# A change to a kernel

A Trainium2 kernel in raw Bass. Each change is traced through the code before it is run; then its result is given, and at the end why.

## The inputs

From the reference program:

~~~python
D_MODEL = 1024
BATCH = 1
SEQ = 128
DEPTH = 2
DEC_BATCH = 1
DEC_SEQ = 512
PAST_LEN = 128
GRID_W = 64
HEAD_DIM = 64
A_HEADS = 6
A_KV = 2
A_GRP = A_HEADS // A_KV
C_HEADS = 6
C_KV = 2
C_GRP = C_HEADS // C_KV
B_GROUPS = 4
B_GROUP_CH = 64
B_WIDTH = B_GROUPS * B_GROUP_CH
A_Q = A_HEADS * HEAD_DIM
A_KVW = A_KV * HEAD_DIM
C_Q = C_HEADS * HEAD_DIM
C_KVW = C_KV * HEAD_DIM
N_BRANCH = 3
WINDOW = 128
BLOCK = 128
CHUNK = 128
N_EXPERTS = 16
EXPERT_FF = 1024
CAP_FACTOR = 2
ROPE_THETA = 10000.0
ROPE_FREQS = HEAD_DIM // 4
EPS = 1e-6
SPLIT_SIZES = (A_Q, A_KVW, A_KVW, B_WIDTH, B_WIDTH, C_Q, C_KVW, C_KVW, N_BRANCH * D_MODEL)
SPLIT_IDX = tuple(int(i) for i in np.cumsum(SPLIT_SIZES)[:-1])
IN_WIDTH = sum(SPLIT_SIZES)
kernel_name = 'hybrid_diffusion_prefix_step'
_drawn_inputs = setup_inputs
def setup_inputs(seed: int = 0) -> dict:
    key = jax.random.key(seed)
    ks = iter(jax.random.split(key, 40))
    def nrm(shape, scale=1.0):
        return jax.random.normal(next(ks), shape, jnp.float32) * scale
    def gain(shape):
        return 1.0 + nrm(shape, 0.02)
    D, E, F = D_MODEL, N_EXPERTS, EXPERT_FF
    return {
        'x_prompt': nrm((BATCH, SEQ, D)),
        'x_sample': nrm((DEC_BATCH, DEC_SEQ, D)),
        'cache_a_k': nrm((DEC_BATCH, DEPTH, PAST_LEN, A_KV, HEAD_DIM)),
        'cache_a_v': nrm((DEC_BATCH, DEPTH, PAST_LEN, A_KV, HEAD_DIM)),
        'cache_c_k': nrm((DEC_BATCH, DEPTH, PAST_LEN, C_KV, HEAD_DIM)),
        'cache_c_v': nrm((DEC_BATCH, DEPTH, PAST_LEN, C_KV, HEAD_DIM)),
        'c': nrm((DEC_BATCH, D)),
        'c_ctx': nrm((D,)),
        'norm1_g': gain((DEPTH, D)),
        'w_mod': nrm((DEPTH, D, 6 * D), 0.5 * D ** -0.5),
        'b_mod': nrm((DEPTH, 6 * D), 0.01),
        'w_in': nrm((DEPTH, D, IN_WIDTH), D ** -0.5),
        'a_q_norm': gain((DEPTH, HEAD_DIM)),
        'a_k_norm': gain((DEPTH, HEAD_DIM)),
        'a_sink': nrm((DEPTH, A_HEADS), 0.5),
        'b_v_norm': gain((DEPTH, B_WIDTH)),
        'b_ws': nrm((DEPTH, B_GROUPS, CHUNK, CHUNK), CHUNK ** -0.5),
        'b_bs': gain((DEPTH, B_GROUPS, CHUNK)),
        'c_q_norm': gain((DEPTH, HEAD_DIM)),
        'c_k_norm': gain((DEPTH, HEAD_DIM)),
        'w_a_o': nrm((DEPTH, A_Q, D), A_Q ** -0.5),
        'w_b_o': nrm((DEPTH, B_WIDTH, D), B_WIDTH ** -0.5),
        'w_c_o': nrm((DEPTH, C_Q, D), C_Q ** -0.5),
        'w_out': nrm((DEPTH, D, D), D ** -0.5),
        'norm2_g': gain((DEPTH, D)),
        'w_router': nrm((DEPTH, D, E), D ** -0.5),
        'b_router': nrm((DEPTH, E), 0.01),
        'w_gate': nrm((DEPTH, E, D, F), D ** -0.5),
        'w_up': nrm((DEPTH, E, D, F), D ** -0.5),
        'w_down': nrm((DEPTH, E, F, D), F ** -0.5),
    }
def setup_inputs(seed=0):
    import zlib
    import numpy as np
    out = dict(_drawn_inputs(seed))
    spreads = {}
    factors = {'cache_a_k': 5.161,
     'cache_a_v': 4.39,
     'cache_c_k': 7.808,
     'cache_c_v': 7.114,
     'norm1_g': 2.931,
     'b_mod': 3.751,
     'a_q_norm': 8.0,
     'a_k_norm': 2.729,
     'a_sink': 8.0,
     'b_v_norm': 8.0,
     'b_bs': 8.0,
     'c_q_norm': 8.0,
     'c_k_norm': 2.906,
     'norm2_g': 6.106,
     'b_router': 8.0}
    for name, (base, spread) in spreads.items():
        noise = np.random.default_rng([zlib.crc32(name.encode()), seed]).standard_normal(out[name].shape)
        drawn = base * np.exp(spread * noise) if base else spread * noise
        out[name] = jnp.asarray(drawn.astype(out[name].dtype))
    for name, factor in factors.items():
        out[name] = (out[name] * factor).astype(out[name].dtype)
    return out
~~~

## The kernel

This version passes the check below. Parts that the changes do not touch are left out, as marked.

~~~python
from contextlib import ExitStack
import concourse.bass as bass
from concourse import mybir
D = 1024
KB = D // 128
NS = 4
NT = NS + 1
N = 128 * NT
DEPTH = 2
HD = 64
E = 16
CS, CP = 64, 16
CT = CS + CP
UB = 4
UNITS_E = 12 * E
AHEAD = 3
ERING = 5
FFC = 6
EPS = 1e-6
SCALE = HD ** -0.5
PARTS = [("gate", 0), ("up", 0)] + [p for e in range(E - 1) for p in (("gate", e + 1), ("down", e), ("up", e + 1))] + \
    [("down", E - 1)]
PART_NO = {p: i for i, p in enumerate(PARTS)}
TURNS_E = [("x", 0)] + [t for p in PARTS for t in ({"gate": [("x", 1)] if p[1] == 0 else [("h", p[1] - 1)],
                                                   "down": [("x", p[1] + 2)] if p[1] + 2 < E else [],
                                                   "up": []}[p[0]])] + [("h", E - 1)]
TURN_E = {t: i for i, t in enumerate(TURNS_E)}
TE = len(TURNS_E)
TURN_AT = {PART_NO[("gate", 0)]: ("x", 1)}
TURN_AT |= {PART_NO[("gate", e + 1)]: ("h", e) for e in range(E - 1)}
TURN_AT |= {PART_NO[("down", e)]: ("x", e + 2) for e in range(E - 2)}
QU, GV, WO = 7, 12, 4
WU = QU + GV + WO
NK = (2, 3, 3)
MC, MR = 8, 16
MODS = MC + MR
UNITS = 16
def unit(u):
    p, kv = divmod(u, 2)
    bi, item = divmod(p, 4)
    return 1 - bi, kv, item, 3 if item == 3 else 4, [4] if item == 3 else [0, 1, 2, 3, 5]
def span(u, b):
    br, kv, item, nt, blocks = unit(u)
    if item == 3 or br == 1 or b == 5:
        return 0, nt
    return max(b - 1, 0), min(b + 2, NS)
def score_steps(u):
    br, kv, item, nt, blocks = unit(u)
    return 1 if item == 3 else (5 if br else 4)
def weave(main, fill):
    out, k = [], 0
    for i, m in enumerate(main):
        out.append(m)
        while k < len(fill) and (k + 1) * len(main) <= (i + 1) * len(fill):
            out += fill[k]
            k += 1
    return out + [t for f in fill[k:] for t in f]
def attention(units):
    def first(u):
        return [("qt", u)] + [("s", u, i) for i in range(score_steps(u))]
    def second(u):
        blocks = unit(u)[4]
        out = []
        for i in range(len(blocks) + 1):
            if i < len(blocks):
                out.append(("st", u, blocks[i]))
            if i:
                out.append(("pv", u, blocks[i - 1]))
        return out
    out, late = first(units[0]) + [("mt", units[0])], []
    for i, u in enumerate(units):
        more = i + 1 < len(units)
        nxt = first(units[i + 1]) if more else []
        own = second(u)
        k = max(len(own) - 3, 1)
        out += weave(own[:k], [[t] for t in late + nxt]) + own[k:-1]
        if more:
            out.append(("mt", units[i + 1]))
        out += [own[-1], ("nm", u)]
        late = [("nt", u // 2)] if u % 2 else []
    return out + late
def steps(l):
    mods = [(l, j) for j in range(MC, MODS)] + ([(l + 1, j) for j in range(MC)] if l + 1 < DEPTH else [])
    pending = []
    def mod():
        if pending:
            return [("ms", *pending.pop())]
        if mods:
            pending.append(mods.pop(0))
            return [("mp", *pending[0])]
        return []
    def part(wu, *parts):
        return [("w", wu, i) for i in parts] if wu < WU else []
    s = []
    if l:
        s += part(0, 0, 1, 2, 3) + part(1, 0, 1, 2, 3)
    s += [("x", 0), ("x", 1), ("x", 2)]
    if l == 0:
        s += [("cond",), ("sq", 0), ("sq", 1)]
        for j in range(MC):
            s.append(("mp", l, j))
            if j:
                s.append(("ms", l, j - 1))
        s += [("ms", l, MC - 1)] + part(0, 0, 1, 2, 3)
    else:
        for i in range(8):
            s += mod()
        s += [("sq", 0), ("sq", 1)]
    s.append(("ht", 0))
    for t in range(NT):
        if t + 3 < NT:
            s.append(("x", t + 3))
        if t + 2 < NT:
            s.append(("sq", t + 2))
        if t + 1 < NT:
            s.append(("ht", t + 1))
        s.append(("q", 0, t))
        if l == 0 and t:
            s += part(1, t - 1)
    s.append(("tab",))
    for t in range(NT):
# ... lines 122 to 168 left out
    def gates(v0, v1, extra=()):
        extra, out = list(extra), []
        for v in range(v0, v1):
            for i in range(4):
                k = [("g", v, i // 2, i % 2)] + mod()
                if i >= 2:
                    k += part(QU + v + 1, 2 * i - 3)
                k.append(("p", v, i // 2, i % 2))
                if i in (1, 2):
                    k += part(QU + v + 1, 2 * i - 2)
                if i == 2 and v + 1 < GV:
                    k.append(("wo", v + 1))
                if extra:
                    k.append(extra.pop(0))
                out.append(k)
        return out
    f += gates(0, 4, [("na", 0, t) for t in range(NT)])
    s += weave(c, f)
    s.append(("kv", 1))
    f = gates(4, 8)
    a = attention(range(8, 16))
    for t in (("kt", 0, 0), ("kt", 0, 1), a.pop(0)):
        s.append(t)
        s += f.pop(0)
    s += weave(a, f)
    s += [("kv", 0), ("xb",), ("rf",)]
    for i, t in enumerate(t for k in gates(8, 12) for t in k):
        s.append(t)
        if i == 9:
            s.append(("rg",))
        if t[0] == "p" and t[3] == 1:
            s.append(("md", 2 * (t[1] % 4) + t[2]))
    s.append(("g1",))
    for w in range(2):
        for t in range(NT):
            s.append(("o", w, t))
            if t:
                s += part(QU + GV + w + 1, t - 1)
            if w == 0 and t:
                s += part(WU - 1, t - 1)
# ... lines 209 to 219 left out
STEPS = [steps(l) for l in range(DEPTH)]
ALL = [(l, *s) for l in range(DEPTH) for s in STEPS[l]]
def number(kinds):
    return {k: i for i, k in enumerate(k for k in ALL if k[1] in kinds)}
FG = number(("mp", "ms", "q", "g", "p", "o"))
def emptied_by_act(k):
    return k[1] in ("mp", "g") or k[1] == "q" and k[3] % 2 == 0
FA = {k: i for i, k in enumerate(k for k in FG if emptied_by_act(k))}
FD = {k: i for i, k in enumerate(k for k in FG if not emptied_by_act(k))}
FG_AT = list(FG)
TN = number(("ws", "kt", "qt", "mt", "nt", "sv", "ob"))
TN_AT = list(TN)
TA = {k: i for i, k in enumerate(k for k in TN if k[1] != "sv")}
TD = {k: i for i, k in enumerate(k for k in TN if k[1] in ("kt", "qt", "nt", "sv", "ob"))}
SN = number(("s",))
STN = number(("st",))
PVN = number(("pv",))
MO = number(("mp",))
MS_ROW = {k: i for i, k in enumerate(k for k in ALL if k[1] == "ms" and k[3] >= MC)}
GN = number(("g",))
PN = number(("p",))
MDN = number(("md",))
NSN = number(("ns",))
ON = number(("o",))
WN = number(("w",))
RN = number(("sq", "nr", "bn", "x1"))
def w_last(l, wu):
    if wu < QU:
        return FG[l, "q", wu, NT - 1]
    if wu < QU + GV:
        return FG[l, "g", wu - QU, 1, 1]
    return FG[l, "o", wu - QU - GV, NT - 1]
def w_slot(l, wu):
    return 2 if wu == WU - 1 else (l * (WU - 1) + wu) % 2
def w_before(l, wu):
    if wu == WU - 1:
        return FG[l, "p", GV - 1, 1, 1]
    if wu >= 2:
        return w_last(l, wu - 2)
    return w_last(l - 1, WU - 3 + wu) if l else None
def q_cols(u):
    return [("c", 0), ("c", 256), ("b", 256), ("b", 0), ("v", 0), ("a", 0), ("a", 256)][u]
EARLY = 5
def early(k):
    return k[0] == 0 and k[1] == "mp" and k[2] == 0 and k[3] < MC
MSLOT = [k for k in MO if not early(k)]
MSN = {k: i for i, k in enumerate(MSLOT)}
E_SLOT_N = [len(range(s, E * FFC, ERING)) for s in range(ERING)]
def w_part(k):
    return k[1] == "w" and k[3] == 0
def released(k):
    l, kind = k[:2]
    first = FG[0, "mp", 0, MC - 1 - EARLY] if l == 0 else -1
    if kind == "w":
        b = w_before(l, k[2])
        return first if b is None or l and k[2] < 2 else b
    if kind == "mp":
        if early(k):
            return FG[0, "mp", 0, k[3] - EARLY] if k[3] >= EARLY else -1
        return FG[MSLOT[MSN[k] - 1]] if MSN[k] else first
    if kind == "wo":
        return FG[l, "p", k[2] - 2, 1, 1] if k[2] >= 2 else first
    return FG[l, "q", 0, NT - 1]
LOADS = [sorted([k for k in ALL if k[0] == l and (k[1] in ("mp", "wo") or w_part(k))] + [(l, "vgain")], key=released)
         for l in range(DEPTH)]
def build(nc, A, outs, scratch):
    f32 = mybir.dt.float32
    f32r = mybir.dt.float32r
    u32 = mybir.dt.uint32
    ALU = mybir.AluOpType
    ACT = mybir.ActivationFunctionType
    AX = mybir.AxisListType
    y_prompt, y_sample, new_a_k, new_a_v, new_c_k, new_c_v = outs
    xs_d, xn_d, g_d, graw_d = scratch
    ctx = ExitStack()
    with ctx:
        def sem(name):
            return ctx.enter_context(nc.semaphore(name))
        end = [(nc.sbuf_base + 31) // 32 * 32]
        def place(name, at, shape, dt=f32):
            t = nc.alloc_sbuf_tensor_at(name, shape, dt, offset=int(at))
            return t
        def small(name, shape, dt=f32):
            n = 4
            for d in shape[1:]:
                n *= d
            at = end[0]
            end[0] += (n + 31) // 32 * 32
            return place(name, at, shape, dt)
        ident = small("ident", [128, 128])
        identr = small("identr", [128, 128], f32r)
# ... lines 311 to 341 left out
        K = 1024
# ... lines 343 to 361 left out
        WR = [place(f"WR{i}", w_at[i], [128, KB, 256]) for i in range(3)]
        WL = [place(f"WL{i}", w_at[i], [128, KB, 256], f32r) for i in range(3)]
        WH = [place(f"WH{i}", (z_hi, z_hi + 8 * K, z_yc + 8 * K)[i], [128, KB, 256], f32r) for i in range(3)]
        MW = place("MW", z_ring + 16 * K, [128, KB, 256])
        MWE = place("MWE", z_ht, [128, EARLY, KB, 256])
        WOR = place("WOR", z_wo, [128, 2, 3, 256])
        WOL = place("WOL", z_wo, [128, 2, 3, 256], f32r)
        WOH = place("WOH", z_wo + 6 * K, [128, 2, 3, 256], f32r)
        HTH = place("HTH", z_ht, [128, KB, N], f32r)
        HTL = place("HTL", z_ht + 20 * K, [128, KB, N], f32r)
        MG = place("MG", z_mg, [128, KB, N])
        YB = place("YB", z_mg, [128, NT, 512])
        TB = place("TB", z_mg + 10 * K, [128, 2, 4, NT, HD])
        SQA = place("SQA", z_mg, [128, 2, 512])
        TMA = place("TMA", z_gs + 2560, [128, 512])
        YC = place("YC", z_yc, [128, NT, 512])
        YA = place("YA", z_ya, [128, NT, 512])
        OBH = place("OBH", z_ob, [128, 2, N], f32r)
        OBL = place("OBL", z_ob + 5 * K, [128, 2, N], f32r)
        OCH = place("OCH", z_oc, [128, 3, N], f32r)
        OCL = place("OCL", z_oc + 7680, [128, 3, N], f32r)
        OAH = place("OAH", z_yc, [128, 3, N], f32r)
        OAL = place("OAL", z_yc + 7680, [128, 3, N], f32r)
        VS = place("VS", z_vs, [128, 2, NT + 1, 2, HD + 1])
# ... lines 386 to 389 left out
        P = place("P", z_p, [128, 3, 512])
        NP = place("NP", z_np, [128, NS, 128])
        MX = place("MX", z_mt, [128, 2, NS, 66], f32r)
        GS = place("GS", z_gs, [128, 2, 320])
        GT = place("GT", z_gs + 2560, [128, 320])
        XS = [place(f"XS{i}", z_oc + 4 * K * i, [128, D]) for i in range(3)]
        XN = [place(f"XN{i}", z_oc + 12 * K + 4 * K * i, [128, D]) for i in range(2)]
        HM = [place(f"HM{i}", (z_oc + 20 * K, z_qs)[i], [128, D]) for i in range(2)]
        SQC = place("SQC", z_p, [128, 2, 512])
        TMC = place("TMC", z_p + 4 * K, [128, 512])
        JUNK = place("JUNK", z_p, [128, D])
        ROPE = place("ROPE", z_ks, [128, 2, NT, HD])
        GAIN = place("GAIN", z_ks + 2560, [128, 4, HD])
        WSR = place("WSR", z_ks + 4 * K, [128, 4, 128])
        WST = place("WST", z_oc + 8 * K, [128, 4, 128])
        VGAIN = place("VGAIN", z_oc + 10 * K, [128, 256])
        SQB = place("SQB", z_oc + 3 * K, [128, NT * 256])
# ... lines 407 to 409 left out
        MTH = place("MTH", z_oc, [128, KB, N], f32r)
        MTL = place("MTL", z_oc + 20 * K, [128, KB, N], f32r)
# ... lines 412 to 415 left out
        XM = [place(f"XM{i}", z_ht + 20 * K + 4 * K * i, [128, D]) for i in range(2)]
        JUNK2 = place("JUNK2", z_ht + 28 * K, [128, D])
        G1 = place("G1", z_ht + 32 * K, [128, 2, D])
        UPD = place("UPD", z_wo, [128, 2, 256])
# ... lines 420 to 430 left out
        ER = [place(f"ER{i}", e_at[i], [128, 4, D]) for i in range(ERING)]
# ... lines 432 to 437 left out
        hh = place("hh", z_m + 23 * K, [CT, D])
        sil = place("sil", z_m + 27 * K, [CT, D])
        osc = place("osc", z_m + 31 * K, [CT, 2, D])
        g2bc = place("g2bc", z_m + 39 * K, [CT, D])
        assert z_m + 43 * K <= z_mg and z_oc + 64 * K <= z_end + 2048
        ps = ctx.enter_context(nc.psum_tensor("ps", [128, 8, 512], f32))
        w_in = [sem(f"w_in{i}") for i in range(3)]
        m_in = sem("m_in")
        early_in = [sem(f"early_in{i}") for i in range(EARLY)]
        wo_in = [sem(f"wo_in{i}") for i in range(2)]
        e_in = [sem(f"e_in{i}") for i in range(ERING)]
        x_in = [sem(f"x_in{i}") for i in range(3)]
        cond_in = sem("cond_in")
        col_in = sem("col_in")
        par_in = sem("par_in")
        PARS = 11
        const_ready = sem("const_ready")
        cond_silu = sem("cond_silu")
        cond_done = sem("cond_done")
        cond_ready = sem("cond_ready")
        fg_done = sem("fg_done")
        f_act = sem("f_act")
        f_dve = sem("f_dve")
        t_done = sem("t_done")
        t_act = sem("t_act")
        t_dve = sem("t_dve")
        row_saved = sem("row_saved")
        mod_ready = sem("mod_ready")
        sq_done = sem("sq_done")
        xn_ready = sem("xn_ready")
        hq_done = sem("hq_done")
# ... lines 469 to 528 left out
        ADDED = [0, 16 * E, 16 * E + 32 * E]
        def rows_in(l, t):
            if l:
                return xs_d[128 * t:128 * t + 128]
            return A["x_sample"][0, 128 * t:128 * t + 128] if t < NS else A["x_prompt"][0]
        def rows_out(l, t):
            if l < DEPTH - 1:
                return xs_d[128 * t:128 * t + 128]
            return y_sample[0, 128 * t:128 * t + 128] if t < NS else y_prompt[0]
        def w_filled(eng, l, wu):
            n = l + 1 if wu == WU - 1 else (l * (WU - 1) + wu) // 2 + 1
            eng.wait_ge(w_in[w_slot(l, wu)], 16 * n)
        def w_free(eng, l, wu):
            b = w_before(l, wu)
            if b is not None:
                eng.wait_ge(fg_done, b + 1)
        def raw_of(n):
            m = n // 2
            return m % ERING, m // ERING, ER[m % ERING][:, 2 * (n % 2):2 * (n % 2) + 2]
        def pair(v):
            return ("B", "C", "A")[v // 4]
        def turned_out(tok, low):
            if tok[0] == "ob":
                o, i = (OBH, OBL)[low], tok[1]
                if i < 2:
                    return o[:, i, 0:512], ps[:, 5]
                return o[:, 0:2, 512:640], ps[:, 5, 0:256].rearrange("p (g n) -> p g n", g=2)
            bi, item = divmod(tok[1], 4)
            o = ((OCH, OCL), (OAH, OAL))[bi][low]
            if item < 3:
                return o[:, item, 0:512], ps[:, 5]
            return o[:, 0:3, 512:640], ps[:, 5, 0:384].rearrange("p (g n) -> p g n", g=3)
        block = ctx.enter_context(nc.Block())
        @block.sync
        def _(sp):
            sp.dma_start(condrow[0:KB], A["c"][0].rearrange("(k p) -> k p", p=128)).then_inc(cond_in, 16)
            sp.dma_start(condrow[KB:2 * KB], A["c_ctx"].rearrange("(k p) -> k p", p=128)).then_inc(cond_in, 16)
            for l in range(DEPTH):
                def load(k):
                    if k[1] == "mp":
                        _, _, lm, j = k
                        src = A["w_mod"][lm, j].rearrange("p (k n) -> p k n", k=KB)
                        if early(k):
                            if j >= EARLY:
                                sp.wait_ge(fg_done, FG[0, "mp", 0, j - EARLY] + 1)
                            sp.dma_start(MWE[:, j % EARLY], src).then_inc(early_in[j % EARLY], 16)
                        else:
                            n = MSN[k]
                            if n:
                                sp.wait_ge(fg_done, FG[MSLOT[n - 1]] + 1)
                            sp.dma_start(MW[:, :, :], src).then_inc(m_in, 16)
                    elif k[1] == "w":
                        wu = k[2]
                        w_free(sp, l, wu)
                        if l and wu < 2:
                            sp.wait_ge(lo_ready, l * UNITS_E)
                        sp.dma_start(WR[w_slot(l, wu)][:, :, :],
                                     A["w_in_out"][l, wu].rearrange("p (k n) -> p k n", k=KB)
                                     ).then_inc(w_in[w_slot(l, wu)], 16)
                    elif k[1] == "vgain":
                        sp.wait_ge(hq_done, l * 4 * NT + 2 * NT)
                        par(VGAIN[:, :], A["b_v_norm"][l:l + 1].to_broadcast([128, 256]))
                    else:
                        v = k[2]
                        nk = NK[v // 4]
                        if v >= 2:
                            sp.wait_ge(fg_done, FG[l, "p", v - 2, 1, 1] + 1)
                        elif l:
                            sp.wait_ge(added, ADDED[l])
                        sp.dma_start(WOR[:, v % 2, 0:nk], A[f"w_o_{pair(v).lower()}"][l, v % 4].rearrange(
                            "p (k n) -> p k n", k=nk)).then_inc(wo_in[v % 2], 16)
                def par(dst, src):
                    sp.dma_start(dst, src).then_inc(par_in, 16)
                ahead = 2 if l else 0
                for k in LOADS[l][:ahead]:
                    load(k)
                if l:
                    sp.wait_ge(added, ADDED[l])
                if l == 0:
                    for k in LOADS[l][:EARLY]:
                        load(k)
                    ahead = EARLY
                    for d in range(DEPTH):
                        sp.dma_start(bcol[:, d], A["b_col"][d]).then_inc(col_in, 16)
                        sp.dma_start(ncol[:, d], A["n_col"][d]).then_inc(col_in, 16)
                par(ROPE[:, :, :, :], A["rope"])
                par(GAIN.rearrange("p a d -> p (a d)"), A["qk_gain"][l:l + 1].to_broadcast([128, 4 * HD]))
                par(WSR[:, :, :], A["b_ws"][l].rearrange("g p q -> p g q"))
                par(sink[:, :], A["a_sink"][l:l + 1].to_broadcast([128, 6]))
                par(brt[:, :], A["b_router"][l:l + 1].to_broadcast([128, E]))
                par(bs[:, :], A["b_bs"][l])
                par(ckraw[:, :, :], A["cache_k"][l])
                par(wr[:, :, :], A["w_router"][l].rearrange("(k p) n -> p k n", p=128))
                for br in range(2):
                    par(VS[:, br, NT, :, 0:HD], A["cache_v"][l, :, br].rearrange("p (v d) -> p v d", v=2))
                for k in LOADS[l][ahead:]:
                    load(k)
                for m in range(E * FFC):
                    if m == 0:
                        sp.wait_ge(fg_done, w_last(l, WU - 1) + 1)
                        sp.wait_ge(md_lo, (l + 1) * KB)
                    if m == 3:
                        sp.wait_ge(x_ready, (l + 1) * WO * NT)
                    if m == 4:
                        sp.wait_ge(xm_ready, (l + 1) * NT)
                    if m >= ERING:
                        sp.wait_ge(lo_ready, l * UNITS_E + 2 * (m - ERING) + 2)
                    p, e = PARTS[m // 2]
                    w = A[f"w_{p}"]
                    sp.dma_start(ER[m % ERING][:, :, :], w[l, e, m % 2].rearrange("p (k n) -> p k n", k=4)
                                 ).then_inc(e_in[m % ERING], 16)
        @block.gpsimd
        def _(pool):
            pool.memset(ident[:, :], 0.0).then_inc(pool_step, 1)
            pool.memset(maskf[:, :, :], 0.0).then_inc(pool_step, 1)
            pool.wait_ge(pool_step, 2)
            pool.affine_select(out=ident[:, :], in_=ident[:, :], compare_op=ALU.not_equal, fill=1.0, base=0,
                               pattern=[[-1, 128]], channel_multiplier=1).then_inc(const_ready, 1)
            pool.affine_select(out=maskf[:, 0], in_=maskf[:, 0], compare_op=ALU.is_ge, fill=-1.0e30, base=0,
                               pattern=[[1, 128]], channel_multiplier=-1).then_inc(const_ready, 1)
            pool.affine_select(out=maskf[:, 1], in_=maskf[:, 1], compare_op=ALU.is_ge, fill=-1.0e30, base=0,
                               pattern=[[-1, 128]], channel_multiplier=1).then_inc(const_ready, 1)
            for l in range(DEPTH):
                for tok in STEPS[l]:
                    kind = tok[0]
                    key = (l, *tok)
                    if kind == "ms" and tok[2] >= MC:
                        pool.wait_ge(f_dve, FD[key] + 1)
                        c = 256 * (tok[2] - MC)
                        pool.dma_start(graw_d[:, c:c + 256], rowb[:, :]).then_inc(row_saved, 16)
                    elif kind == "kv":
# ... lines 660 to 686 left out
                    elif kind == "g1":
                        pool.wait_ge(g_saved, 32 * (l + 1))
                        pool.wait_ge(fg_done, FG[l, "g", GV - 1, 1, 1] + 1)
                        for s in range(2):
                            pool.dma_start(G1[:, s], g_d[s, 0:1].to_broadcast([128, D])).then_inc(g1_in, 16)
                        pool.wait_ge(md_lo, KB * (l + 1))
                        for a in range(2):
                            for s in range(2):
                                pool.dma_start(M2[:, a, s], g_d[s, 1 + a:2 + a].to_broadcast([128, D])
                                               ).then_inc(m2_in, 16)
                    elif kind == "h2":
# ... lines 698 to 705 left out
                pool.sem_inc(moe_init, 1)
                pool.dma_start(g2bc[0:CS], g_d[0, 3:4, :].to_broadcast([CS, D])).then_inc(g2_in, 16)
                pool.dma_start(g2bc[CS:CT], g_d[1, 3:4, :].to_broadcast([CP, D])).then_inc(g2_in, 16)
                for n in range(AHEAD):
                    pool.wait_ge(hi_ready, l * UNITS_E + n + 1)
# ... lines 711 to 713 left out
                def gather(e):
                    if e >= 2:
                        pool.wait_ge(te_done, l * 2 * TE + 2 * TURN_E["x", e - 2] + 2)
                    pool.indirect_dma_start(xg[:, e % 2], None, xn_d,
                                            bass.IndirectOffsetOnAxis(ap=idxs[:, e:e + 1], axis=0)
                                            ).then_inc(xg_ready[e % 2], 16)
                def add(e):
                    pool.wait_ge(out_ready, l * E + e + 1)
                    pool.wait_ge(added, ADDED[l] + 16 * (1 + l // (DEPTH - 1)) * e)
                    o = osc[:, e % 2]
                    if l < DEPTH - 1:
                        pool.indirect_dma_start(xs_d, bass.IndirectOffsetOnAxis(ap=idxs[:, e:e + 1], axis=0), o, None,
                                                compute_op=ALU.add).then_inc(added, 16)
                    else:
                        pool.indirect_dma_start(y_sample[0], bass.IndirectOffsetOnAxis(ap=idxs[0:CS, e:e + 1], axis=0),
                                                o[0:CS], None, compute_op=ALU.add).then_inc(added, 16)
                        pool.indirect_dma_start(y_prompt[0], bass.IndirectOffsetOnAxis(ap=idxp[:, e:e + 1], axis=0),
                                                o[CS:CT], None, compute_op=ALU.add).then_inc(added, 16)
# ... lines 732 to 740 left out
        def _(pe):
# ... lines 742 to 745 left out
            def bank_of(key):
                n = FG[key]
                if n >= 2:
                    b = FG_AT[n - 2]
                    if b in FA:
                        pe.wait_ge(f_act, FA[b] + 1)
                    else:
                        pe.wait_ge(f_dve, FD[b] + 1)
                return 6 + n % 2
            def t_bank(key):
                n = TN[key]
                if n:
                    b = TN_AT[n - 1]
                    if b in TD:
                        pe.wait_ge(t_dve, TD[b] + 1)
                    else:
                        pe.wait_ge(t_act, TA[b] + 1)
            def turned(srcs):
                for i, s in enumerate(srcs):
                    last = nc.tensor.transpose(ps[:, 5, 128 * i:128 * i + 128], s, ident[:, :])
                last.then_inc(t_done, 1)
            def h_turn(n, src):
                for h in range(2):
                    pe.wait_ge(hq_free[h], n)
                    for k in range(4):
                        last = nc.tensor.transpose(ps[:, 2 + h, 128 * k:128 * k + 128],
                                                   src[:, 512 * h + 128 * k:512 * h + 128 * k + 128], ident[:, :])
                    last.then_inc(hq_done, 1)
            for l in range(DEPTH):
                for tok in STEPS[l]:
                    kind = tok[0]
                    key = (l, *tok)
                    if kind == "mp":
                        _, lm, j = tok
                        if early(key):
# ... lines 781 to 791 left out
                    elif kind == "ms":
                        _, lm, j = tok
                        pe.wait_ge(f_act, FA[l, "mp", lm, j] + 1)
                        bank = bank_of(key)
                        src = part[:, MO[l, "mp", lm, j] % 2]
                        if j < MC:
                            for c in range(2):
                                last = nc.tensor.matmul(ps[:, bank, 2 * c:2 * c + 2], src[:, 128 * c:128 * c + 128],
# ... lines 800 to 851 left out
                        _, w0, t = tok
                        if w0 == 0 and t == 0:
                            pe.wait_ge(md_lo, (l + 1) * KB)
                        wu = QU + GV + w0
                        bank = bank_of(key)
                        w = w_slot(l, wu)
                        c = slice(128 * t, 128 * t + 128)
                        for k in range(KB):
                            if t == 0 and k % 2 == 0:
                                pe.wait_ge(w_low, WN[l, "w", wu, k // 2] + 1)
                            for i, (a, b) in enumerate(((MTH, WH), (MTH, WL), (MTL, WH))):
                                last = nc.tensor.matmul(ps[:, bank, 0:256], a[:, k, c], b[w][:, k],
                                                        start=k == 0 and i == 0, stop=k == KB - 1 and i == 2)
                        last.then_inc(fg_done, 1)
                    elif kind == "ws":
                        pe.wait_ge(par_in, 16 * (l * PARS + PARS - 1))
                        t_bank(key)
                        turned([WSR[:, g] for g in range(4)])
                    elif kind == "kt":
                        _, br, i = tok
                        y = (YA, YC)[br]
                        if i == 0:
                            pe.wait_ge(y_ready, (2 * l + (2 - br)) * NT)
                        t_bank(key)
                        rows = [y[:, t, 384:512] for t in range(NT)] + [ckraw[:, br]]
                        turned(rows[0:4] if i == 0 else rows[4:6])
                    elif kind == "qt":
                        br, kv, item, nt, blocks = unit(tok[1])
                        y = (YA, YC)[br]
                        t_bank(key)
                        pairs = [(t, item) for t in range(nt)] if item < 3 else [(NS, g) for g in range(3)]
# ... lines 883 to 899 left out
                    elif kind == "s":
# ... lines 901 to 903 left out
                        if i == 0:
                            pe.wait_ge(t_act, TA[l, "qt", u] + 1)
                            if u % 8 == 0:
                                pe.wait_ge(t_dve, TD[l, "kt", br, 1] + 1)
# ... lines 908 to 939 left out
                        last.then_inc(s_done, 1)
                    elif kind == "mt":
                        u = tok[1]
                        nt = unit(u)[3]
# ... lines 944 to 948 left out
                        last.then_inc(t_done, 1)
                    elif kind == "st":
                        _, u, b = tok
                        br, kv, item, nt, blocks = unit(u)
                        n = STN[key]
                        if b == blocks[0]:
                            pe.wait_ge(t_dve, TD[l, "qt", u] + 1)
                            pe.wait_ge(t_act, TA[l, "mt", u] + 1)
                        pe.wait_ge(p_ready, max(n - 1, 0))
                        lo, hi = span(u, b)
# ... lines 959 to 970 left out
                        last.then_inc(st_done, 1)
                    elif kind == "pv":
                        _, u, b = tok
                        br, kv, item, nt, blocks = unit(u)
# ... lines 975 to 1066 left out
        def _(act):
            copy = lambda out, src, **kw: nc.scalar.activation(out, src, ACT.Copy, **kw)
            def root(out, src):
                nc.scalar.activation(out, src, ACT.Sqrt, bias=eps[:, :]).then_inc(rs_ready, 1)
# ... lines 1071 to 1074 left out
            for l in range(DEPTH):
                for tok in STEPS[l]:
# ... lines 1077 to 1085 left out
                    elif kind == "sq":
                        t = tok[1]
                        act.wait_ge(x_in[t % 3], 16 * (l * len(range(t % 3, NT, 3)) + t // 3 + 1))
                        nc.scalar.activation(JUNK[:, :], XS[t % 3][:, :], ACT.Square, scale=D ** -0.5,
                                             accum_out=st5[:, t:t + 1]).then_inc(sq_done, 1)
                        act.wait_ge(sq_done, l * NT + t + 1)
                        root(rs5[:, t:t + 1], st5[:, t:t + 1])
                    elif kind == "mp":
                        _, lm, j = tok
                        n = MO[key]
# ... lines 1096 to 1169 left out
                    elif kind == "kt":
                        _, br, i = tok
                        act.wait_ge(t_done, TN[key] + 1)
                        if i == 0 and br == 0:
                            act.wait_ge(st_done, STN[l, "st", 7, 4] + 1)
                        c = slice(0, 512) if i == 0 else slice(512, 768)
                        n = c.stop - c.start
                        copy(KS1[0:64, 0, c], ps[0:64, 5, 0:n])
                        copy(KS1[0:64, 1, c], ps[64:128, 5, 0:n])
                        copy(KS1[64:128, 1, c], ps[64:128, 5, 0:n]).then_inc(t_act, 1)
                    elif kind == "qt":
                        u = tok[1]
                        n = 128 * unit(u)[3]
                        half = slice(64 * (u % 2), 64 * (u % 2) + 64)
                        act.wait_ge(t_done, TN[key] + 1)
                        if u >= 2:
                            act.wait_ge(st_done, STN[l, "st", u - 2, unit(u - 2)[4][-1]] + 1)
                        copy(QS1[0:64, u % 2, 0:n], ps[half, 5, 0:n])
                        copy(QS1[64:128, u % 2, 0:n], ps[half, 5, 0:n]).then_inc(t_act, 1)
                    elif kind == "mt":
                        u = tok[1]
                        br, kv, item, nt, blocks = unit(u)
                        act.wait_ge(t_done, TN[key] + 1)
                        copy(QS2[64:65, u % 2, 0:128 * nt], ps[64:65, 5, 0:128 * nt], scale=-1.0).then_inc(t_act, 1)
                        if br == 0:
# ... lines 1195 to 1204 left out
                            last.then_inc(es_ready, 1)
                    elif kind == "st":
                        _, u, b = tok
                        n = STN[key]
# ... lines 1209 to 1256 left out
                def hi(n):
                    slot, load, raw = raw_of(n)
                    act.wait_ge(e_in[slot], 16 * (l * E_SLOT_N[slot] + load + 1))
                    if n >= UB:
                        act.wait_ge(unit_used, l * UNITS_E + n - UB + 1)
                    copy(w_hi[:, n % UB], raw).then_inc(hi_ready, 1)
                def turned_hi(kind, e):
                    i = TURN_E[kind, e]
                    dst = xT[:, e % 2] if kind == "x" else hT
                    for h in range(2):
                        act.wait_ge(te_done, l * 2 * TE + 2 * i + h + 1)
                        copy(dst[:, 0, 4 * h:4 * h + 4], ps[:, 6 + h, 0:4 * CT].rearrange("p (k n) -> p k n", k=4)
                             ).then_inc(te_hi, 1)
# ... lines 1270 to 1289 left out
        def _(dve):
            steps_ = [0]
            TT, TS, STT = nc.vector.tensor_tensor, nc.vector.tensor_scalar, nc.vector.scalar_tensor_tensor
            def mark(ins):
                steps_[0] += 1
                ins.then_inc(dve_step, 1)
            def done(behind=0):
                dve.wait_ge(dve_step, steps_[0] - behind)
            def link(ins):
                mark(ins)
                done()
# ... lines 1301 to 1310 left out
            for l in range(DEPTH):
                for tok in STEPS[l]:
# ... lines 1313 to 1321 left out
                    elif kind == "ms":
                        _, lm, j = tok
                        dve.wait_ge(fg_done, FG[key] + 1)
                        bank = 6 + FG[key] % 2
                        if j < MC:
                            dve.wait_ge(col_in, 64)
                            a, k = divmod(2 * j, KB)
                            TT(modcol[:, lm, a, k:k + 2], ps[:, bank, 0:4].rearrange("p (k s) -> p k s", s=2),
                               bcol[:, lm, 2 * j:2 * j + 2, None].to_broadcast([128, 2, 2]), ALU.add
                               ).then_inc(f_dve, 1)
                        else:
                            dve.wait_ge(row_saved, 16 * MS_ROW[key])
                            nc.vector.tensor_copy(rowb[:, :], ps[0:2, bank, 0:256]).then_inc(f_dve, 1)
                        if (lm, j) == (l + 1, MC - 1) or (lm, j) == (0, MC - 1):
                            dve.wait_ge(f_dve, FD[key] + 1)
                            STT(modcol[:, lm, 1], modcol[:, lm, 1], 1.0, ncol[:, lm, :, None].to_broadcast([128, KB, 2]),
                                ALU.add, ALU.mult).then_inc(mod_ready, 1)
                    elif kind == "w":
                        _, wu, i = tok
                        s = w_slot(l, wu)
                        c = slice(2 * i, 2 * i + 2)
                        dve.wait_ge(w_high, WN[key] + 1)
                        TT(WL[s][:, c], WR[s][:, c], WH[s][:, c].bitcast(f32), ALU.subtract).then_inc(w_low, 1)
                    elif kind == "wo":
                        v = tok[1]
                        nk = NK[v // 4]
                        dve.wait_ge(wo_high, l * GV + v + 1)
                        TT(WOL[:, v % 2, 0:nk], WOR[:, v % 2, 0:nk], WOH[:, v % 2, 0:nk].bitcast(f32), ALU.subtract
                           ).then_inc(wo_low, 1)
                    elif kind == "tab":
                        dve.wait_ge(par_in, 16 * (l * PARS + PARS - 1))
                        link(TS(sink8[:, :], sink[:, :], 1.0 / SCALE, None, ALU.mult))
                        for a in range(4):
                            TT(TB[:, 0, a], ROPE[:, 0], GAIN[:, a:a + 1].to_broadcast([128, NT, HD]), ALU.mult)
                            s5 = ROPE[:, 1].rearrange("p t (a b c) -> p t a b c", a=2, b=2)
                            o5 = TB[:, 1, a].rearrange("p t (a b c) -> p t a b c", a=2, b=2)
                            g4 = GAIN[:, a].rearrange("p (a b c) -> p a b c", a=2, b=2)
                            for b in range(2):
                                TT(o5[:, :, :, b], s5[:, :, :, b],
                                   g4[:, None, :, 1 - b].to_broadcast([128, NT, 2, 16]), ALU.mult)
                        TS(MX[:, :, :, :].rearrange("p a t n -> p (a t n)"), ROPE[:, :, :, :].rearrange(
                            "p a t n -> p (a t n)")[:, 0:2 * NS * 66], 0.0, None, ALU.mult)
                        link(nc.vector.memset(VS[:, :, :, :, HD:HD + 1], 1.0))
                    elif kind == "ht":
                        t = tok[1]
                        s = 0 if t < NS else 1
# ... lines 1368 to 1401 left out
                    elif kind == "na":
# ... lines 1403 to 1407 left out
                        yh = y.rearrange("p (h d) -> p h d", h=8)
                        link(TT(yh, yh, rs8[:, 8 * t:8 * t + 8, None].to_broadcast([128, 8, HD]), ALU.mult))
                        y5 = y.rearrange("p (h a b c) -> p h a b c", h=8, a=2, b=2)
                        t5 = tm[:, :].rearrange("p (h a b c) -> p h a b c", h=8, a=2, b=2)
                        for i, (h0, n) in enumerate(((0, 6), (6, 2))):
                            s4 = TB[:, 1, 2 * br + i, t].rearrange("p (a b c) -> p a b c", a=2, b=2)
                            for b in range(2):
                                mark(TT(t5[:, h0:h0 + n, :, b], y5[:, h0:h0 + n, :, 1 - b],
                                        s4[:, None, :, b].to_broadcast([128, n, 2, 16]), ALU.mult))
                        done()
                        for i, (h0, n) in enumerate(((0, 6), (6, 2))):
                            mark(TT(yh[:, h0:h0 + n], yh[:, h0:h0 + n],
                                    TB[:, 0, 2 * br + i, t:t + 1].to_broadcast([128, n, HD]), ALU.mult))
                        done()
                        TT(y, y, tm[:, :], ALU.add).then_inc(y_ready, 1)
                    elif kind == "bn":
                        dve.wait_ge(gelu_done, 2 * l + 2)
                        nc.vector.tensor_reduce(st4[:, :], SQB[:, :].rearrange("p (h d) -> p h d", h=4 * NT),
                                                axis=AX.X, op=ALU.add).then_inc(st4_ready, 1)
                        dve.wait_ge(par_in, 16 * (l * PARS + PARS))
                        v = YB[:, :, 256:512]
                        link(TT(v, v, VGAIN[:, None, :].to_broadcast([128, NT, 256]), ALU.mult))
                        dve.wait_ge(rs_ready, RN[key] + 1)
                        link(nc.vector.reciprocal(rs4[:, :], rs4[:, :]))
                        for t in range(NT):
                            vt = YB[:, t, 256:512].rearrange("p (g c) -> p g c", g=4)
                            last = TT(vt, vt, rs4[:, 4 * t:4 * t + 4, None].to_broadcast([128, 4, HD]), ALU.mult)
                        last.then_inc(v_ready, 1)
                    elif kind == "sv":
                        dve.wait_ge(t_done, TN[key] + 1)
                        if tok[1] == 0:
                            dve.wait_ge(v_ready, l + 1)
                        for i, t in enumerate(range(2 * tok[1], min(2 * tok[1] + 2, NT))):
                            for g in range(4):
                                u = YB[:, t, 64 * g:64 * g + 64]
# ... lines 1443 to 1445 left out
                    elif kind == "kt":
# ... lines 1447 to 1457 left out
                        TT(KS1[64:128, 1, c], ps[64:128, 5, 0:n], KS1[64:128, 1, c].bitcast(f32),
                           ALU.subtract).then_inc(t_dve, 1)
                    elif kind == "qt":
                        u = tok[1]
                        n = 128 * unit(u)[3]
# ... lines 1463 to 1466 left out
                    elif kind == "s":
# ... lines 1468 to 1479 left out
                        if i == score_steps(u) - 1:
                            dve.wait_ge(s_red, n + 1)
                            g = l * UNITS + u
                            if g >= 2:
                                dve.wait_ge(t_act, TA[list(k for k in TA if k[1] == "mt")[g - 2]] + 1)
                            out = MX[:, u % 2, 0:nt, 64]
                            if br and item < 3:
# ... lines 1487 to 1497 left out
                            dve.wait_ge(mx_ready, l * UNITS + u + 1)
                    elif kind == "nm":
                        u = tok[1]
                        br, kv, item, nt, blocks = unit(u)
                        p = u // 2
                        dve.wait_ge(pv_done, PVN[l, "pv", u, blocks[-1]] + 1)
                        o = ps[:, 4, 0:65 * nt].rearrange("p (t n) -> p t n", t=nt)
                        if br == 0:
# ... lines 1506 to 1512 left out
                        TT(NP[:, 0:nt, HD * kv:HD * kv + HD], o[:, :, 0:HD],
                           rden[:, 0:nt, None].to_broadcast([128, nt, HD]), ALU.mult).then_inc(n_ready, 1)
                    elif kind in ("nt", "ob"):
                        dve.wait_ge(t_act, TA[key] + 1)
# ... lines 1517 to 1572 left out
                dve.wait_ge(rt_done, l + 1)
                bc = lambda a: a[:, :, None].to_broadcast([128, NT, E])
                link(TT(aff[:, :, :], ps[:, 4, 0:NT * E].rearrange("p (t e) -> p t e", t=NT),
                        brt[:, None, :].to_broadcast([128, NT, E]), ALU.add))
                link(nc.vector.tensor_reduce(rmax[:, :], aff[:, :, :], axis=AX.X, op=ALU.max))
                TT(aff[:, :, :], aff[:, :, :], bc(rmax), ALU.subtract).then_inc(lg_ready, 1)
# ... lines 1579 to 1606 left out
                def lo(n):
                    dve.wait_ge(hi_ready, l * UNITS_E + n + 1)
                    TT(w_lo[:, n % UB], raw_of(n)[2], w_hi[:, n % UB].bitcast(f32), ALU.subtract).then_inc(lo_ready, 1)
                def turned_lo(kind, e):
                    i = TURN_E[kind, e]
                    dst = xT[:, e % 2] if kind == "x" else hT
                    for h in range(2):
                        dve.wait_ge(te_hi, l * 2 * TE + 2 * i + h + 1)
                        TT(dst[:, 1, 4 * h:4 * h + 4], ps[:, 6 + h, 0:4 * CT].rearrange("p (k n) -> p k n", k=4),
                           dst[:, 0, 4 * h:4 * h + 4].bitcast(f32), ALU.subtract).then_inc(te_free, 1)
# ... lines 1617 to 1634 left out
                dve.wait_ge(lo_ready, l * UNITS_E + AHEAD)
                for p in range(len(PARTS)):
                    for q in range(4):
                        n = 4 * p + q
# ... lines 1639 to 1644 left out
                    if p == PART_NO["up", E - 1]:
                        after_part(p)
                        turned_lo("h", E - 1)
                after_part(len(PARTS) - 1)
def kernel(**inputs):
    import numpy as np
# ... lines 1651 to 1653 left out
    def units(w, rows=KB):
        n = w.shape[2] // 256
        return w.reshape(DEPTH, rows, 128, n, 256).transpose(0, 3, 2, 1, 4).reshape(DEPTH, n, 128, rows * 256)
# ... lines 1657 to 1691 left out
    for k, v in a.items():
        arrays[f"in_{k}"] = np.ascontiguousarray(v)
        aps[k] = nc.dram_tensor(f"in_{k}", v.shape, f32, kind="ExternalInput").ap()
    shapes = [(1, 128, D), (1, 512, D)] + [(1, DEPTH, 128, 2, HD)] * 4
    outs = [nc.dram_tensor(f"out_{i}", s, f32, kind="ExternalOutput").ap() for i, s in enumerate(shapes)]
    scratch = [nc.dram_tensor(n, s, f32, kind="Internal").ap()
# ... lines 1698 to 1702 left out
~~~

## The check

Each version is built for the chip and then run in the instruction-level simulator with its race detector on. The run must end, and the outputs must be finite and agree with the reference within bounds. A version can fail by a data race, a semaphore race, a deadlock, NaN or inf, wrong values, a read of memory that it has not written, or a refusal by the build. The simulator fills memory that was never written with NaN and refuses most reads of bytes that still belong to an earlier tile.

## Change 1, to the kernel above

~~~diff
--- before.py
+++ after.py
@@ -55,6 +55,17 @@
             out += fill[k]
             k += 1
     return out + [t for f in fill[k:] for t in f]
+LOAD = {"st": 10, "pv": 9, "s": 6, "qt": 4, "mt": 4, "nt": 4, "nm": 0}
+def weave_by_load(main, fill):
+    total = sum(LOAD[m[0]] for m in main)
+    out, k, at = [], 0, 0
+    for m in main:
+        out.append(m)
+        at += LOAD[m[0]]
+        while k < len(fill) and (k + 1) * total <= at * len(fill) + total // 2:
+            out += fill[k]
+            k += 1
+    return out + [t for f in fill[k:] for t in f]
 def attention(units):
     def first(u):
         return [("qt", u)] + [("s", u, i) for i in range(score_steps(u))]
@@ -103,7 +114,7 @@
                 s.append(("ms", l, j - 1))
         s += [("ms", l, MC - 1)] + part(0, 0, 1, 2, 3)
     else:
-        for i in range(8):
+        for i in range(3):
             s += mod()
         s += [("sq", 0), ("sq", 1)]
     s.append(("ht", 0))
@@ -183,14 +194,14 @@
                 out.append(k)
         return out
     f += gates(0, 4, [("na", 0, t) for t in range(NT)])
-    s += weave(c, f)
+    s += weave_by_load(c, f)
     s.append(("kv", 1))
     f = gates(4, 8)
     a = attention(range(8, 16))
     for t in (("kt", 0, 0), ("kt", 0, 1), a.pop(0)):
         s.append(t)
         s += f.pop(0)
-    s += weave(a, f)
+    s += weave_by_load(a, f)
     s += [("kv", 0), ("xb",), ("rf",)]
     for i, t in enumerate(t for k in gates(8, 12) for t in k):
         s.append(t)
@@ -278,7 +289,7 @@
             return FG[0, "mp", 0, k[3] - EARLY] if k[3] >= EARLY else -1
         return FG[MSLOT[MSN[k] - 1]] if MSN[k] else first
     if kind == "wo":
-        return FG[l, "p", k[2] - 2, 1, 1] if k[2] >= 2 else first
+        return FG[l, "p", k[2] - 2, 1, 1] if k[2] >= 2 else FG[l, "mp", l, MC + 1] if l else first
     return FG[l, "q", 0, NT - 1]
 LOADS = [sorted([k for k in ALL if k[0] == l and (k[1] in ("mp", "wo") or w_part(k))] + [(l, "vgain")], key=released)
          for l in range(DEPTH)]
@@ -450,7 +461,8 @@
         cond_in = sem("cond_in")
         col_in = sem("col_in")
         par_in = sem("par_in")
-        PARS = 11
+        vg_in = sem("vg_in")
+        PARS = 10
         const_ready = sem("const_ready")
         cond_silu = sem("cond_silu")
         cond_done = sem("cond_done")
@@ -587,7 +599,7 @@
                                      ).then_inc(w_in[w_slot(l, wu)], 16)
                     elif k[1] == "vgain":
                         sp.wait_ge(hq_done, l * 4 * NT + 2 * NT)
-                        par(VGAIN[:, :], A["b_v_norm"][l:l + 1].to_broadcast([128, 256]))
+                        sp.dma_start(VGAIN[:, :], A["b_v_norm"][l:l + 1].to_broadcast([128, 256])).then_inc(vg_in, 16)
                     else:
                         v = k[2]
                         nk = NK[v // 4]
@@ -599,7 +611,7 @@
                             "p (k n) -> p k n", k=nk)).then_inc(wo_in[v % 2], 16)
                 def par(dst, src):
                     sp.dma_start(dst, src).then_inc(par_in, 16)
-                ahead = 2 if l else 0
+                ahead = 4 if l else 0
                 for k in LOADS[l][:ahead]:
                     load(k)
                 if l:
@@ -864,7 +876,7 @@
                                                         start=k == 0 and i == 0, stop=k == KB - 1 and i == 2)
                         last.then_inc(fg_done, 1)
                     elif kind == "ws":
-                        pe.wait_ge(par_in, 16 * (l * PARS + PARS - 1))
+                        pe.wait_ge(par_in, 16 * (l * PARS + PARS))
                         t_bank(key)
                         turned([WSR[:, g] for g in range(4)])
                     elif kind == "kt":
@@ -1349,7 +1361,7 @@
                         TT(WOL[:, v % 2, 0:nk], WOR[:, v % 2, 0:nk], WOH[:, v % 2, 0:nk].bitcast(f32), ALU.subtract
                            ).then_inc(wo_low, 1)
                     elif kind == "tab":
-                        dve.wait_ge(par_in, 16 * (l * PARS + PARS - 1))
+                        dve.wait_ge(par_in, 16 * (l * PARS + PARS))
                         link(TS(sink8[:, :], sink[:, :], 1.0 / SCALE, None, ALU.mult))
                         for a in range(4):
                             TT(TB[:, 0, a], ROPE[:, 0], GAIN[:, a:a + 1].to_broadcast([128, NT, HD]), ALU.mult)
@@ -1424,7 +1436,7 @@
                         dve.wait_ge(gelu_done, 2 * l + 2)
                         nc.vector.tensor_reduce(st4[:, :], SQB[:, :].rearrange("p (h d) -> p h d", h=4 * NT),
                                                 axis=AX.X, op=ALU.add).then_inc(st4_ready, 1)
-                        dve.wait_ge(par_in, 16 * (l * PARS + PARS))
+                        dve.wait_ge(vg_in, 16 * (l + 1))
                         v = YB[:, :, 256:512]
                         link(TT(v, v, VGAIN[:, None, :].to_broadcast([128, NT, 256]), ALU.mult))
                         dve.wait_ge(rs_ready, RN[key] + 1)
~~~

### Trace

1. The hunks in order.
- `LOAD` and `weave_by_load` are added; the two big interleavings (`c` with gates 0-3, `a` with gates 4-7) use them.
- Layer 1 issues 3 `mod()` calls before `("sq", 0)`, formerly 8.
- `released` gives `wo` 0 and 1 of layer 1 the value `FG[1,"mp",1,9]`, formerly -1.
- A semaphore `vg_in` is added and `PARS` becomes 10; `VGAIN` increments `vg_in`.
- `ahead` for layer 1 goes from 2 to 4.
- `ws` and `tab` wait for `16 * (l * PARS + PARS)`; `bn` waits for `vg_in` at `16 * (l + 1)`.

2. Does `LOAD[m[0]]` find every key? `attention` emits `qt`, `s`, `mt`, `st`, `pv`, `nm` and `nt`, all present. For `a`, `a.pop(0)` removes only `("qt", 8)`, so no lookup fails. The lines that form `c` are left out (`steps` is partly left out). A `kt` in `c` would raise KeyError; the printed lines do not show one.

3. Does the new weave lose or duplicate fill? Take `gates(4,8)`, 16 groups, of which three go out beforehand, leaving 13. After the first `s`, `at` = 6: `1*total <= 78 + total//2` is false for a total of several hundred. Near the middle, `at = total/2` gives `k + 1 <= 7`, so seven groups are out. At the last token `at = total`, and `k + 1 <= 13.5` lets all 13 out; the return appends any rest. Order inside each list is kept, and each token appears once.

4. Can a fill token now precede something it needs? Gates 4-7 are `pair` "C", whose outputs come from units 0-7. These belong to the first interleaving, which ends before `("kv", 1)`. Gates 8-11 are "A" and follow the whole of `a`. Gates 0-3 are "B" and read `OBH`, made by `ob`, whose position is in left-out lines. The old weave also spread those gates through `c`, and the `na` extras keep their places relative to gate tokens. Bank 5 (`TN`) is used by transposes in attention, banks 6 and 7 (`FG`) by gates, and both numberings are recomputed from `ALL`, so `bank_of` and `t_bank` follow the new order. Pool, PE, ACT and DVE walk the same `STEPS`, so their waits on earlier tokens form no cycle among them.

5. Do three `mod()` calls leave work unfinished? They give `mp 8`, `ms 8`, `mp 9`, with `(1, 9)` pending. Layer 1 has 16 entries, so 32 calls are needed; 29 remain. Gates 0-7 make 8*4 = 32 calls, so `ms 23` is out before `("rf",)`. Layer 0 needs 32 calls for its own rows from the same 32 and is unchanged. No module column is computed in layer 1, since `l + 1 < DEPTH` is false.

6. Does the long gap between `mp 9` and `ms 9` break `part`? The slot is `MO % 2`. `mp 10` follows `ms 9` and takes the other slot; `mp 11` reuses the slot of 9 after `ms 9` in order. `ms` waits for `f_act` of its `mp`. FG neighbours still alternate banks, and `bank_of` waits for the reader of n-2. The placement of `part` is left out, so an alias of it cannot be excluded from the lines.

7. The sorted `LOADS[1]`: `w 0` and `w 1` have -1. `mp 8` has the number of layer 0's last `mp`, `mp 9` has `FG[1,"mp",1,8]`, and `mp 10`, `wo 0` and `wo 1` share `FG[1,"mp",1,9]`. The first four are therefore `w 0`, `w 1`, `mp 8`, `mp 9`. The key `(1,"mp",1,9)` exists in `FG`, because step 5 puts it at the head of the layer.

8. Can SP hang before the parameter loads? `mp 9` waits `fg_done` for `mp 8`. PE reaches `mp 8` first among its layer 1 tokens. It needs `m_in`, already issued, and an old bank released by layer 0. Nothing in that chain uses ROPE or the other `par` data. `added` comes from `add(e)` on Pool, which waits `out_ready`, not SP's next loads. After it come ten `par` loads, then `mp 10` on `mp 9` and then `wo`. Neither `mp` needs `wo`, so this closes as no deadlock.

9. Is the earlier write to `MW` ordered with the experts? It was behind `added`; now it is behind `w 0`, where SP executes `sp.wait_ge(lo_ready, l * UNITS_E)`, 192. That counts every `lo(n)`, and each follows `hi(n)`, so all reads of all `ER` slots are complete. `MW` is `z_ring + 16 * K`, 8 KiB. Whether those bytes are in an `ER` slot or under `w_hi`, `xg` or `osc` depends on left-out placements. `WR` 0 and 1 are already loaded under this same condition. The last layer 0 reader of `MW` itself is closed by `fg_done` of the previous `MSLOT`.

10. Does PE now write bank 6 or 7 while an expert reader is active? `turned_hi` and `turned_lo` read banks 6 and 7, ending with turn `("h", 15)`. The last down product reads `hT`, whose low half `turned_lo` finishes with `te_free`. PE's wait for it is left out, but that product needs both halves. `mp 8` follows it on PE, and the Trainium skill's TensorE page says matmuls start and complete in program order. The bank reads therefore precede `mp 8` if the product waits for its operand.

11. `m_in` with both loads early: `mp 9` is issued only after `mp 8` consumed its full increment, so two loads are never in flight on it. The DMA page's caution about two transfers sharing one semaphore does not bite.

12. The parameter count: ROPE, GAIN, WSR, sink, brt, bs, ckraw, wr and two `VS` are ten, which matches `PARS = 10`. Waits are 160 in layer 0 and 320 in layer 1, each a full total. Layer 1's increments are issued only after `added`, long after the layer 0 waits. A left-out wait still at `PARS - 1` would be partial; both printed ones are altered.

13. `vg_in`: 16, then 32, one load per layer. The second load waits `hq_done` 30, which is behind layer 0's `bn`. Its sort value is `FG[1,"q",0,4]`, and every load ahead of it has a value no larger, so `bn` gets its data. Since `hq_done` at 10 plus the base covers all `ht` turns, `XS2`, which shares these bytes, has been consumed as before.

14. `wo` 0 and 1 in layer 1 now follow `mp 10`, later than before but still after `added`, which covers `UPD` in `z_wo`. Their readers wait `wo_in`, so delay alone cannot corrupt them.

15. Weighing: no printed line yields a fault. The riskiest new access is the `MW` load of `mp 8` ahead of `added`; `sp.wait_ge(lo_ready, l * UNITS_E)` closes it against the expert ring. The remaining doubt is a hidden alias of `MW`, which would be a data race, then a token kind missing from `LOAD`. The forecast is a pass.

Verdict before the run: it passes the check (chance of passing: 77 in 100).

### Result

The version passed the check. It also gave the right result on a Trainium2 chip.

## Why change 1 passed

A near version failed with a semaphore race:

~~~text
SemaphoreRace: SP (I-540) increments semaphore 121:par_in from 336 to 352 and is not ordered after DVE (I-22072)'s wait for it >= 336, which can be met by SP (I-521) (incremented it to 192), SP (I-522) (incremented it to 208), SP (I-523) (incremented it to 224), SP (I-524) (incremented it to 240), SP (I-525) (incremented it to 256), SP (I-526) (incremented it to 272), SP (I-527) (incremented it to 288), SP (I-528) (incremented it to 304), SP (I-529) (incremented it to 320), SP (I-530) (incremented it to 336) and also by SP (I-522) (incremented it to 208), SP (I-523) (incremented it to 224), SP (I-524) (incremented it to 240), SP (I-525) (incremented it to 256), SP (I-526) (incremented it to  [cut]
~~~

From that version to this one:

~~~diff
--- before.py
+++ after.py
@@ -462,5 +462,6 @@
         col_in = sem("col_in")
         par_in = sem("par_in")
-        PARS = 11
+        vg_in = sem("vg_in")
+        PARS = 10
         const_ready = sem("const_ready")
         cond_silu = sem("cond_silu")
@@ -599,5 +600,5 @@
                     elif k[1] == "vgain":
                         sp.wait_ge(hq_done, l * 4 * NT + 2 * NT)
-                        par(VGAIN[:, :], A["b_v_norm"][l:l + 1].to_broadcast([128, 256]))
+                        sp.dma_start(VGAIN[:, :], A["b_v_norm"][l:l + 1].to_broadcast([128, 256])).then_inc(vg_in, 16)
                     else:
                         v = k[2]
@@ -876,5 +877,5 @@
                         last.then_inc(fg_done, 1)
                     elif kind == "ws":
-                        pe.wait_ge(par_in, 16 * (l * PARS + PARS - 1))
+                        pe.wait_ge(par_in, 16 * (l * PARS + PARS))
                         t_bank(key)
                         turned([WSR[:, g] for g in range(4)])
@@ -1361,5 +1362,5 @@
                            ).then_inc(wo_low, 1)
                     elif kind == "tab":
-                        dve.wait_ge(par_in, 16 * (l * PARS + PARS - 1))
+                        dve.wait_ge(par_in, 16 * (l * PARS + PARS))
                         link(TS(sink8[:, :], sink[:, :], 1.0 / SCALE, None, ALU.mult))
                         for a in range(4):
@@ -1436,5 +1437,5 @@
                         nc.vector.tensor_reduce(st4[:, :], SQB[:, :].rearrange("p (h d) -> p h d", h=4 * NT),
                                                 axis=AX.X, op=ALU.add).then_inc(st4_ready, 1)
-                        dve.wait_ge(par_in, 16 * (l * PARS + PARS))
+                        dve.wait_ge(vg_in, 16 * (l + 1))
                         v = YB[:, :, 256:512]
                         link(TT(v, v, VGAIN[:, None, :].to_broadcast([128, NT, 256]), ALU.mult))
~~~

The easiest place to break was the `tab` wait of layer 1. The near version counted eleven loads on `par_in`. After layer 0 it stood at 176, the ten parameter loads I-521 to I-530 brought it to 336, and I-540 brought it to 352. `tab` waited for `16 * (l * PARS + PARS - 1)`, which is 336, so it needed ten of layer 1's increments.

I-540 is the `VGAIN` load. It waits for `hq_done` at 30, and no printed line orders it after the wait in `tab`. The message's second set starts at I-522, so the late increment can likely stand in for I-521. DVE could then pass with ROPE missing.

`.then_inc(vg_in, 16)` removes that increment. With `PARS = 10` the layer 1 wait is 320, exactly the sum of all ten loads of each layer. Layer 0's wait of 160 precedes layer 1's loads, which stand behind `sp.wait_ge(added, ADDED[l])`. The rule is the message's; the DMA page likewise warns of two transfers sharing one semaphore. The original kernel has the same `PARS - 1` wait and passed. What protected it is not traced here.

The trace in hindsight. The forecast was right. Step 12 decided it: ten loads, with waits of 160 and 320 that are full totals. It did not say that the `VGAIN` load could stand in for a missing parameter load, which the near version shows; step 13 checked the counts 16 and 32 of `vg_in`, the place of its load and the bytes it shares. Step 5 is right that layer 0 needs 32 calls for its own rows, but it leaves out the 8 column entries for layer 1: `mods` there has 16 + 8 = 24 entries, so 48 calls in all. Gates 0 to 11 supply 48. Steps 2, 4, 6, 9, 10 and 14 rested partly on left-out lines. The result settles their doubts for this build: no missing `LOAD` key, and no harmful alias of `MW` or `part` reported.

To carry over. When loads are reordered around a partial-count wait such as `PARS - 1`, check whether the excluded DMA is ordered after that wait, or is issued only after the counted loads have landed; if neither holds, its increment can stand in for a load that the wait needs.
